# A change to a kernel

A Trainium2 kernel in Tile. Each change is traced through the code before it is run; then its result is given, and at the end why.

## The inputs

From the reference program:

~~~python
D_MODEL = 1024
BATCH = 1
SEQ = 2048
DEPTH = 1
DEC_BATCH = 8
DEC_SEQ = 16
PAST_LEN = 2048
CHUNK = 64
Q_BLOCK = 128
N_MEM = 256
H_FOX = 8
DH_FOX = 64
H_RET = 4
DK_RET = 128
DV_RET = 256
H_MEM = 4
DH_MEM = 128
W_FOX = H_FOX * DH_FOX
W_RET_QK = H_RET * DK_RET
W_RET_V = H_RET * DV_RET
W_MEM = H_MEM * DH_MEM
N_BRANCH = 3
D_IN = 4 * W_FOX + H_FOX + 2 * W_RET_QK + 2 * W_RET_V + 2 * W_MEM + N_BRANCH * D_MODEL
FORGET_BIAS = 3.0
ROPE_BASE = 10000.0
EPS = 1e-6
kernel_name = 'hybrid_fox_retention_memory_stream_step'
_drawn_inputs = setup_inputs
def setup_inputs(seed: int = 0) -> dict:
    key = jax.random.key(seed)
    ks = jax.random.split(key, 24)
    f32 = jnp.float32
    def nrm(k, shape, scale):
        return jax.random.normal(k, shape, f32) * scale
    return {
        'x_prompt': nrm(ks[0], (BATCH, SEQ, D_MODEL), 1.0),
        'x_sample': nrm(ks[1], (DEC_BATCH, DEC_SEQ, D_MODEL), 1.0),
        'mem_prompt': nrm(ks[2], (BATCH, N_MEM, D_MODEL), 1.0),
        'cache_fox_k': nrm(ks[3], (DEPTH, DEC_BATCH, PAST_LEN, H_FOX, DH_FOX), 1.0),
        'cache_fox_v': nrm(ks[4], (DEPTH, DEC_BATCH, PAST_LEN, H_FOX, DH_FOX), 1.0),
        'cache_fox_logf': jax.nn.log_sigmoid(FORGET_BIAS + nrm(ks[5], (DEPTH, DEC_BATCH, PAST_LEN, H_FOX), 1.0)),
        'state_ret': nrm(ks[6], (DEPTH, DEC_BATCH, H_RET, DK_RET, DV_RET), 0.5),
        'cache_mem_k': nrm(ks[7], (DEPTH, DEC_BATCH, N_MEM, H_MEM, DH_MEM), 1.0),
        'cache_mem_v': nrm(ks[8], (DEPTH, DEC_BATCH, N_MEM, H_MEM, DH_MEM), 1.0),
        'g_norm': 1.0 + nrm(ks[9], (DEPTH, D_MODEL), 0.02),
        'g_mem_norm': 1.0 + nrm(ks[10], (DEPTH, D_MODEL), 0.02),
        'w_in': nrm(ks[11], (DEPTH, D_MODEL, D_IN), D_MODEL ** -0.5),
        'b_f': FORGET_BIAS + nrm(ks[12], (DEPTH, H_FOX), 0.1),
        'b_merge': nrm(ks[13], (DEPTH, N_BRANCH * D_MODEL), 0.02),
        'g_fox_q': 1.0 + nrm(ks[14], (DEPTH, DH_FOX), 0.02),
        'g_fox_k': 1.0 + nrm(ks[15], (DEPTH, DH_FOX), 0.02),
        'g_mem_q': 1.0 + nrm(ks[16], (DEPTH, DH_MEM), 0.02),
        'g_mem_k': 1.0 + nrm(ks[17], (DEPTH, DH_MEM), 0.02),
        'w_mem_kv': nrm(ks[18], (DEPTH, D_MODEL, 2 * W_MEM), D_MODEL ** -0.5),
        'w_p_fox': nrm(ks[19], (DEPTH, W_FOX, D_MODEL), W_FOX ** -0.5),
        'w_p_ret': nrm(ks[20], (DEPTH, W_RET_V, D_MODEL), W_RET_V ** -0.5),
        'w_p_mem': nrm(ks[21], (DEPTH, W_MEM, D_MODEL), W_MEM ** -0.5),
        'w_out': nrm(ks[22], (DEPTH, D_MODEL, D_MODEL), D_MODEL ** -0.5),
    }
def setup_inputs(seed=0):
    import zlib
    import numpy as np
    out = dict(_drawn_inputs(seed))
    spreads = {}
    factors = {'cache_fox_logf': 17.244,
     'g_mem_norm': 2.919,
     'b_merge': 8.0,
     'g_fox_q': 24.06,
     'g_fox_k': 9.161,
     'g_mem_q': 8.0,
     'g_mem_k': 2.909}
    for name, (base, spread) in spreads.items():
        noise = np.random.default_rng([zlib.crc32(name.encode()), seed]).standard_normal(out[name].shape)
        drawn = base * np.exp(spread * noise) if base else spread * noise
        out[name] = __import__('jax').numpy.asarray(drawn.astype(out[name].dtype))
    for name, factor in factors.items():
        out[name] = (out[name] * factor).astype(out[name].dtype)
    return out
~~~

## The kernel

This version passes the check below. Parts that the changes do not touch are left out, as marked.

~~~python
from contextlib import ExitStack
import numpy as np
import concourse.bass as bass
import concourse.tile as tile
from concourse import mybir
from concourse._compat import with_exitstack
F32 = mybir.dt.float32
F32R = mybir.dt.float32r
BF16 = mybir.dt.bfloat16
I32 = mybir.dt.int32
AF = mybir.ActivationFunctionType
ALU = mybir.AluOpType
# ... lines 13 to 15 left out
P = 128
D = 1024
EPS = 1e-6
SEQ = 2048
NB, TS = 8, 16
# ... lines 21 to 27 left out
SAMPLE = 16
THIRDS = [((0, 1, 2), (3, 4, 5)), ((6, 7, 8), (9, 10, 11)), ((12, 13), (14, 15))]
OUT_W = {2: 256, 3: 512, 4: 512}
# ... lines 31 to 35 left out
def _consts():
# ... lines 37 to 54 left out
    half = 64
# ... lines 56 to 62 left out
def body(ctx: ExitStack, tc: tile.TileContext, a, o, stop=99):
    nc = tc.nc
    V, S, G, T = nc.vector, nc.scalar, nc.gpsimd, nc.tensor
    S.preload_act_table_set("exp_and_others")
    cp = ctx.enter_context(tc.tile_pool(name="const", bufs=1))
    sp = ctx.enter_context(tc.tile_pool(name="small", bufs=3))
    dr = ctx.enter_context(tc.tile_pool(name="dram", bufs=1, space=DRAM))
    ps = {}
    def psum_pools(stack, **bufs):
        ps.clear()
        for n, k in bufs.items():
            ps[n] = stack.enter_context(tc.tile_pool(name="ps_" + n, bufs=k, space=PSUM))
    def psum_more(stack, side, **bufs):
        for n, k in bufs.items():
            ps[n] = stack.enter_context(tc.tile_pool(name="ps_" + n, bufs=k, space=PSUM, side=side))
    banks = []
    def pmm():
        n = banks.pop(0)
        banks.append(n)
        return ps[n].tile([P, 512], F32, name=n)
    def ptp(dt=F32):
        return ps["tp"].tile([P, 512], dt, name="tp")
# ... lines 85 to 90 left out
    def pdt(dt=F32):
        return ps["tp"].tile([P, 512], dt, name="tp")
# ... lines 93 to 110 left out
    def constants():
# ... lines 112 to 116 left out
        nc.sync.dma_start(gq, a["g_fox_q"].partition_broadcast(P))
        V.tensor_scalar(gq, gq, 0.125, None, ALU.mult)
        nc.sync.dma_start(gk, a["g_fox_k"].partition_broadcast(P))
        nc.sync.dma_start(gmq, a["g_mem_q"].partition_broadcast(P))
        nc.sync.dma_start(gmk, a["g_mem_k"].partition_broadcast(P))
        nc.sync.dma_start(bfb, a["b_f"].partition_broadcast(P))
# ... lines 123 to 150 left out
    def f32(t):
        return t.bitcast(F32)
    def dma(out, in_):
        nc.sync.dma_start(out, in_)
    def rsqrt(ms, n, scale):
        v = sp.tile([P, 16], F32, name="rs_v")[:, :n]
        y = sp.tile([P, 16], F32, name="rs_y")[:, :n]
        t = sp.tile([P, 16], F32, name="rs_t")[:, :n]
        V.tensor_scalar(v, ms, scale, EPS, ALU.mult, ALU.add)
        V.tensor_scalar(y.bitcast(I32), v.bitcast(I32), -0.5, 1597463007.0, ALU.mult, ALU.add)
        for _ in range(3):
            V.tensor_tensor(t, y, y, ALU.mult)
            V.scalar_tensor_tensor(t, t, -0.5, v, ALU.mult, ALU.mult)
            V.scalar_tensor_tensor(y, t, 1.5, y, ALU.add, ALU.mult)
        return y
    def split(h, l, src, eng=None):
        if eng is None:
            S.copy(h, src)
        else:
            eng.tensor_copy(h, src)
        V.tensor_tensor(l, src, f32(h), ALU.subtract)
    def wload_plain(wp, src, chunks, cols, eng=None):
        wh = wp.tile([P, 2048], F32R, name="wh")
        wl = wp.tile([P, 2048], F32R, name="wl")
        n = chunks * cols
        whv = wh[:, :n].rearrange("p (c n) -> p c n", n=cols)
        wlv = wl[:, :n].rearrange("p (c n) -> p c n", n=cols)
        sv = src.rearrange("(c p) n -> p c n", p=P)
        hc = chunks // 2
        for i in range(2):
            raw = wp.tile([P, 1024], F32, name="wraw")
            rv = raw[:, :hc * cols].rearrange("p (c n) -> p c n", n=cols)
            dma(rv, sv[:, i * hc:(i + 1) * hc])
            S.copy(whv[:, i * hc:(i + 1) * hc], rv)
            (eng if eng and i else V).tensor_tensor(wlv[:, i * hc:(i + 1) * hc], rv, f32(whv[:, i * hc:(i + 1) * hc]), ALU.subtract)
        return whv, wlv
    def mm3(out, lh, ll, rh, rl, first, last):
        T.matmul(out, lh, rh, start=first, stop=False)
        T.matmul(out, lh, rl, start=False, stop=False)
        T.matmul(out, ll, rh, start=False, stop=last)
    A11, A12, A22, S1, S2, S3, S4 = range(7)
    B11, B21, B22, T1, T2, T3, T4 = range(7)
    BLOCKS = {B11: (0, 0), B21: (1, 0), B22: (1, 1)}
    WR, WO, RAW = 5, 5, 4
    def projection(hp, wp, pw):
        ho = [[hp.tile([P, 4, 384], F32R, name=f"ho{k}{i}") for i in range(2)] for k in range(7)]
        def norm(srcs, gt, start=None):
            n = len(srcs)
            ms = sp.tile([P, 2], F32, name="n_ms")
            xs = [pw.tile([P, D], F32, name="x") for _ in srcs]
            for x, src in zip(xs, srcs):
                dma(x, src)
            if start:
                start()
            for i, x in enumerate(xs):
                z = pw.tile([P, D], BF16, name="hll")
                S.activation(z, x, AF.Square, accum_out=ms[:, i:i + 1])
            r = rsqrt(ms[:, :n], n, 1.0 / D)
            for i, x in enumerate(xs):
                V.scalar_tensor_tensor(x, x, r[:, i:i + 1], gt, ALU.mult, ALU.mult)
            return xs
        def xT(x, half):
            p = ptp()
            for j in range(4):
                c = 4 * half + j
                T.transpose(p[:, j * P:(j + 1) * P], x[:, c * P:(c + 1) * P], ident)
            return p.rearrange("p (c t) -> p c t", t=P)
        def put(k, cs, src, eng=None):
            h, l = ho[k][0][:, :, cs], ho[k][1][:, :, cs]
            S.copy(h, src)
            (eng or V).tensor_tensor(l, src, f32(h), ALU.subtract)
        def a_sums(p11, p21, p12, p22, cs, w):
            def tmp(nm):
                return pw.tile([P, 512], F32, name=nm).rearrange("p (c t) -> p c t", c=4)[:, :, :w]
            a11, a21, s = tmp("hlh"), tmp("hll"), tmp("hlh")
            b = p11()
            S.copy(a11, b)
            put(A11, cs, b)
            b = p21()
            S.copy(a21, b)
            b = p22()
            V.tensor_tensor(s, b, a21, ALU.add)
            put(A22, cs, b)
            G.tensor_tensor(a21, a11, a21, ALU.subtract)
            put(S1, cs, s)
            G.tensor_tensor(s, s, a11, ALU.subtract)
            put(S3, cs, a21, G)
            put(S2, cs, s)
            b = p12()
# ... lines 240 to 250 stand in the diff
                S.copy(v[half], xT(x, half))
            a_sums(lambda: v[0][:, :, :64], lambda: v[0][:, :, 64:], lambda: v[1][:, :, :64], lambda: v[1][:, :, 64:],
# ... lines 253 to 274 stand in the diff
                        t = block(*BLOCKS[k])
                    else:
                        t = raw()
                        dma(t, sums[k])
                    yield put_w(t, V)
                return
            r = {k: block(*BLOCKS[k]) for k in (B11, B21)}
            r12, r22 = block(0, 1), block(1, 1)
            def total(k, out, x, y, op):
                G.tensor_tensor(out, x, y, op)
                if sums:
                    dma(sums[k], out)
                return out
            yield put_w(r[B11], V)
            t3 = total(T3, raw(), r22, r12, ALU.subtract)
            t1 = total(T1, r12, r12, r[B11], ALU.subtract)
            t2 = total(T2, r[B11], r[B11], t3, ALU.add)
            yield put_w(r[B21], V)
            yield put_w(t2, V)
            t4 = total(T4, r[B21], r[B21], t2, ALU.subtract)
            yield put_w(t1, V)
            yield put_w(t3, G)
            yield put_w(r22, V)
            yield put_w(t4, G)
        def bank(n, w):
            return ps[n].tile([P, 512], F32, name=n)[:, :w]
        def prod(out, lh, ll, rh, rl, first, last):
            for c in range(4):
                T.matmul(out, lh(c), rh(c), start=first and c == 0, stop=False, skip_group_check=True)
                T.matmul(out, lh(c), rl(c), start=False, stop=False, skip_group_check=True)
                T.matmul(out, ll(c), rh(c), start=False, stop=last and c == 3, skip_group_check=True)
        def unit(mm, w, sink):
            t = {}
            def keep(nm):
                t[nm] = pw.tile([P, 384], F32, name="kp", bufs=6)[:, :w]
                S.copy(t[nm], t["a"])
            def p0():
                t["a"] = bank("a", w)
                mm(t["a"], A11, 0, True, False)
                keep("c1")
            def p1():
                b = bank("b", w)
                mm(b, A12, 1, True, True)
                sink(0, 0, b, t["c1"])
            def p2():
                mm(t["a"], S2, 2, False, False)
                keep("u2")
            def p3():
                t["c"] = bank("b", w)
                mm(t["c"], S1, 3, True, False)
            def p4():
                mm(t["a"], S3, 4, False, False)
                keep("u3")
                sink(1, 1, t["c"], t["u3"])
            def p5():
                mm(t["c"], S4, 5, False, True)
                sink(0, 1, t["c"], t["u2"])
            def p6():
                mm(t["a"], A22, 6, False, True)
                sink(1, 0, t["a"], None)
            return [p0, p1, p2, p3, p4, p5, p6]
        def natural(i, ops, w, done):
            t = {}
            cs = slice(i * P, (i + 1) * P)
            def mm(out, ka, k, first, last):
                prod(out, lambda c: ho[ka][0][:, c, cs], lambda c: ho[ka][1][:, c, cs],
                     lambda c: ops[k][0][:, c], lambda c: ops[k][1][:, c], first, last)
            def sink(r, n, in0, in1):
                if "raw" not in t:
                    t["raw"] = pw.tile([P, 1040], F32, name="raw", bufs=RAW)[:, :4 * w].rearrange("p (t n) -> p t n", t=2)
                d = t["raw"][:, r, n * w:(n + 1) * w]
                if in1 is None:
                    S.copy(d, in0)
                else:
                    V.tensor_tensor(d, in0, in1, ALU.add)
            return unit(mm, w, sink), lambda: done(t["raw"])
        def natural_sample(ops, w, done):
            t = {}
            cs = slice(256, 384)
            def mm(out, ka, k, first, last):
                prod(out, lambda c: ho[ka][0][:, c, cs], lambda c: ho[ka][1][:, c, cs],
                     lambda c: ops[k][0][:, c], lambda c: ops[k][1][:, c], first, last)
            def p0():
                t["a"] = bank("a", w)
                mm(t["a"], A11, 0, True, False)
                t["c1"] = pw.tile([P, 384], F32, name="kp", bufs=6)[:, :w]
                S.copy(t["c1"], t["a"])
            def p1():
                b = bank("b", w)
                mm(b, A12, 1, True, True)
                t["raw"] = pw.tile([P, 1040], F32, name="raw", bufs=RAW)
                V.tensor_tensor(t["raw"][:, :w], b, t["c1"], ALU.add)
            def p3():
                mm(t["a"], A11, 3, False, False)
            def p5():
                mm(t["a"], A12, 5, False, True)
                S.copy(t["raw"][:, w:2 * w], t["a"])
            return [p0, p1, None, p3, None, p5, None], lambda: done(t["raw"][:, :2 * w].unsqueeze(1))
        def rows(dst, ts, w, c0=0):
            v = dst[:, c0:c0 + w].rearrange("(s p) c -> p s c", p=P)
            return v[:, ts[0]:ts[0] + 1] if len(ts) == 1 else v[:, ts[0]:ts[1] + 1:ts[1] - ts[0]]
        def out_rows(name, ts, w):
            if ts[0] == SAMPLE:
                return o[name + "_s"].unsqueeze(1)
            return rows(o[name + "_p"], ts, w)
        def headnorm(raw, n, nh, dh, gt):
            flat = raw[:, :n * 512]
            sq = pw.tile([P, 1024], F32, name="x")
            S.activation(sq[:, :n * 512], flat, AF.Square)
            k = n * nh
            ms = sp.tile([P, 16], F32, name="hn_ms")[:, :k]
            V.tensor_reduce(ms, sq[:, :n * 512].rearrange("p (k d) -> p k d", d=dh), AX.X, ALU.add)
            r = rsqrt(ms, k, 1.0 / dh)
            r3 = flat.rearrange("p (k d) -> p k d", d=dh)
            G.tensor_tensor(r3, r3, gt.unsqueeze(1).broadcast_to([P, k, dh]), ALU.mult)
            V.tensor_tensor(r3, r3, r.unsqueeze(2).broadcast_to([P, k, dh]), ALU.mult)
        def store_T(raw, n, ts, dH, dL):
            for i in range(n):
# ... lines 393 to 395 left out
                h = pw.tile([P, 512], F32R, name="hlh")
                l = pw.tile([P, 512], F32R, name="hll")
# ... lines 398 to 401 left out
        later = []
        clock = [0]
        def put_off(g):
            later.append((clock[0] + 3, g))
        def n512(raw, n):
            return raw.rearrange("p t n -> p (t n)")
        def do_qk(which, gt, dH, dL):
            def f(raw, n, ts):
                headnorm(n512(raw, n), n, 8, 64, gt)
# ... lines 411 to 417 left out
        def do_v(raw, n, ts):
            dma(out_rows("fv", ts, 512), raw[:, :, :512])
            for i in range(n):
                vt = pw.tile([P, 1024], F32R, name="x").rearrange("p (h d) -> p h d", h=8)
                r3 = raw[:, i, :512].rearrange("p (h d) -> p h d", d=64)
                S.copy(vt[:, :, :64], r3)
                V.tensor_tensor(vt[:, :, 64:], r3, f32(vt)[:, :, :64], ALU.subtract)
                dma(f32(vhl)[ts[i] * P:(ts[i] + 1) * P], f32(vt))
                V.tensor_tensor(zf[:, ts[i]], raw[:, i, 512:520], bfb, ALU.add)
        def do_rope(which, dst):
            def f(raw, n, ts):
                flat = n512(raw, n)
                if which == "k":
                    so = K_KS + (4 if ts[0] == SAMPLE else 0)
                    x4 = flat.rearrange("p (t h d) -> p t h d", t=n, h=4)
                    G.tensor_tensor(x4, x4, kc[:, so:so + 4].unsqueeze(1).unsqueeze(3).broadcast_to([P, n, 4, P]), ALU.mult)
                rt = pw.tile([P, 2, 192], F32, name="hll")[:, :n]
                dma(rt, rows(a["rope"], ts, 192))
                rb = pw.tile([P, 1024], F32, name="x")[:, :n * 512]
                b5 = rb.rearrange("p (s h k d) -> p s h k d", s=n, k=2, d=64)
                x5 = flat.rearrange("p (s h k d) -> p s h k d", s=n, k=2, d=64)
                for k in range(2):
                    G.tensor_tensor(b5[:, :, :, k], x5[:, :, :, 1 - k],
# ... lines 441 to 443 left out
                V.tensor_tensor(flat, flat, rb, ALU.add)
                dma(rows(dst, ts, 512), raw)
            return f
        def do_rv(gi):
            def f(raw, n, ts):
                dma(rows(rvd, ts, 512, gi * 512), raw)
            return f
        def do_rg(gi):
            def f(raw, n, ts):
                flat = n512(raw, n)
                t = pw.tile([P, 1024], F32, name="x")[:, :n * 512]
                S.activation(t, flat, AF.Tanh, scale=0.5)
                V.scalar_tensor_tensor(flat, t, 1.0, flat, ALU.add, ALU.mult)
                dma(rows(rgd, ts, 512, gi * 512), raw)
            return f
        def tgroup(ops, third, evac):
            N = 320 if len(third[0]) == 2 else 384
            units = []
            for f in range(2):
                fs = slice(f * P, (f + 1) * P)
                def mm(out, ka, k, first, last, fs=fs):
                    prod(out, lambda c: ops[k][0][:, c, fs], lambda c: ops[k][1][:, c, fs],
                         lambda c: ho[ka][0][:, c, :N], lambda c: ho[ka][1][:, c, :N], first, last)
                units.append((unit(mm, N, lambda t, n, in0, in1, f=f: evac(in0, in1, n * 256 + f * P, third, t)), None))
            return units
        def store_f(dst, r0, third, t, tile_):
            m = len(third[t]) * P
            c = third[t][0] * P
            dma(dst[r0:r0 + P, c:c + m], tile_[:, :m])
# ... lines 473 to 486 stand in the diff
                store_f(dst, r0, third, t, th)
            return ev
# ... lines 489 to 495 stand in the diff
                else:
                    V.tensor_tensor(z, in0, in1, ALU.add)
                    S.activation(z, z, AF.Tanh, scale=0.5, bias=bm[:, fc:fc + 1])
                store_f(gtd, gi * 512 + r0, third, t, z)
            return ev
        gn = pw.tile([P, D], F32, name="gn", bufs=1)
        def do_mk(raw, n, ts):
            headnorm(n512(raw, n), n, 4, 128, gmk)
            dma(rows(o["mk_p"], ts, 512), raw)
            put_off(lambda: store_T(raw, n, ts, mkH, mkL))
        def do_mv(raw, n, ts):
            dma(rows(o["mv_p"], ts, 512), raw)
            dma(rows(mvd, ts, 512), raw)
        win = a["w_in"]
        nat = {
            "fk": (C_FK, do_qk("k", gk, ktH, ktL)), "fq": (C_FQ, do_qk("q", gq, qtH, qtL)), "fv": (C_FV, do_v),
            "rk": (C_RK, do_rope("k", rkd)), "rq": (C_RQ, do_rope("q", rqd)),
            "rv0": (C_RV, do_rv(0)), "rv1": (C_RV + 512, do_rv(1)), "rg0": (C_RG, do_rg(0)), "rg1": (C_RG + 512, do_rg(1)),
            "mq": (C_MQ, do_mq),
        }
        fm = {"fg": (C_FG, silu_evac(fgd)), "mg": (C_MG, silu_evac(mgd))}
        for g6 in range(6):
            fm[f"gl{g6}"] = (C_GL + g6 * 512, gate_evac(g6))
        order = ["rv0", "fk", "gl0", "fq", "gl1", "fv", "gl2", "rk", "gl3", "rq", "gl4", "mq", "gl5", "mg", "fg", "rg0", "rg1", "rv1"]
# ... lines 520 to 548 stand in the diff
                    u = [natural(i, ops, w, fn_of(fn, 2, ts)) for i, ts in enumerate(tp)]
# ... lines 550 to 596 stand in the diff
    psum_pools(stage, a=3, b=3, tp=2)
    with tc.tile_pool(name="hp", bufs=1) as hp, tc.tile_pool(name="w", bufs=2) as wp, tc.tile_pool(name="pw", bufs=2) as pw:
        projection(hp, wp, pw)
    stage.close()
    def forget(fp):
        w = NSLOT * 8
        zz = zf.rearrange("p s h -> p (s h)")
        def st(nm):
            return fp.tile([P, NSLOT * 8], F32, name=nm)
        e, u, wv, w2, q = st("ls_e"), st("ls_u"), st("ls_w"), st("ls_w2"), st("ls_q")
        V.scalar_tensor_tensor(u, zz, -1.0, zz, ALU.mult, ALU.max)
        S.activation(e, u, AF.Exp, scale=-1.0)
        V.tensor_scalar(u, e, 2.0, None, ALU.add)
        V.reciprocal(u, u)
# ... lines 611 to 613 left out
        for j in range(7, 0, -1):
            V.scalar_tensor_tensor(q, q, 1.0 / (2 * j + 1), w2, ALU.add, ALU.mult)
        V.scalar_tensor_tensor(q, q, 1.0, wv, ALU.add, ALU.mult)
        lf = fp.tile([P, NSLOT, 8], F32, name="lf")
        V.tensor_scalar(u, zz, 0.0, None, ALU.min)
        V.scalar_tensor_tensor(lf.rearrange("p s h -> p (s h)"), q, -2.0, u, ALU.mult, ALU.add)
        dma(o["logf_p"].rearrange("(s p) h -> p s h", p=P), lf[:, :16])
        V.tensor_copy(lfs, lf[:, SAMPLE])
        dma(o["logf_s"], lfs)
        dma(lfd, lfs)
        def row(nm, dt=F32):
            return fp.tile([8, SEQ], dt, name=nm)
        yield
        one = row("ra", F32R)
        G.memset(f32(one), 1.0)
# ... lines 629 to 632 left out
        for i in range(16):
# ... lines 634 to 636 left out
            if i % 4 == 3:
                S.copy(lr[:, (i // 4) * 512:(i // 4 + 1) * 512], p[:8, :])
        yield
        V.tensor_tensor_scan(cr, lr, lr, 0.0, ALU.add, ALU.bypass)
        ch = row("ra", F32R)
        S.copy(ch, cr)
        V.tensor_tensor(cl, cr, f32(ch), ALU.subtract)
        dma(f32(crq)[:, 0], f32(ch))
        dma(f32(crq)[:, 1], f32(cl))
        for r, t, nm in ((2, ch, "rb"), (3, cl, "rc")):
            ng = row(nm, F32R)
# ... lines 648 to 650 left out
    def wave(units, skew=1):
        live, units, step = [], list(units), 0
        while live or units:
            if units and step % skew == 0:
                live.append(units.pop(0))
            step += 1
            for u in list(live):
                try:
                    next(u)
                except StopIteration:
                    live.remove(u)
            yield
    def paced(g, n, total):
        for _ in g:
            yield total / n
    def weave(*streams):
        live = [[g, 0.0, n] for g, n in streams]
        while live:
            s = min(live, key=lambda v: v[1] / v[2])
            try:
                s[1] += next(s[0]) or 1
            except StopIteration:
# ... lines 673 to 685 left out
    def ret_parts(rw, q, k, v):
# ... lines 687 to 690 left out
        for src, dst in ((q, qt), (k, kt)):
            p = ptp()
            for h in range(4):
                T.transpose(p[:, h * P:(h + 1) * P], src[:, h * P:(h + 1) * P], ident)
            S.copy(dst, p)
        S.copy(qh, qt)
        G.tensor_tensor(ql, qt, f32(qh), ALU.subtract)
        knh = rw.tile([P, 512], F32R, name="knh")
        knl = rw.tile([P, 512], F32R, name="knl")
        S.copy(knh, k)
        G.tensor_tensor(knl, k, f32(knh), ALU.subtract)
        vh = rw.tile([P, 1024], F32R, name="vh")
        vl = rw.tile([P, 1024], F32R, name="vl")
        S.copy(vh, v)
        G.tensor_tensor(vl, v, f32(vh), ALU.subtract)
        return qt, kt, qh, ql, knh, knl, vh, vl
    def ret_scores(rw, qt, kt, mask, nm="sm"):
        sc = prm()
        for h in range(4):
            c = slice(h * P, (h + 1) * P)
            T.matmul(sc[:, c], kt[:, c], qt[:, c], start=True, stop=True)
        sm = rw.tile([P, 512], F32, name=nm, bufs=1)
        V.tensor_tensor(sm, sc, mask, ALU.mult)
        smh = rw.tile([P, 512], F32R, name="smh")
        sml = rw.tile([P, 512], F32R, name="sml")
        S.copy(smh, sm)
# ... lines 717 to 732 stand in the diff
            hc = slice(h * 256, (h + 1) * 256)
            G.tensor_scalar(g[:, hc], g[:, hc], sa[:, h:h + 1], 0.5, ALU.mult, ALU.mult)
            V.scalar_tensor_tensor(y[:, hc], ob[:, h], mv[:, h, 0:1], g[:, hc], ALU.subtract, ALU.mult)
        return y
    def ret_store(rw, y, t):
        for k2 in range(2):
            p = ptp()
            for j in range(4):
                c = 4 * k2 + j
                T.transpose(p[:, j * P:(j + 1) * P], y[:, c * P:(c + 1) * P], ident)
            yt = rw.tile([P, 4, P], F32, name="yt")
            S.copy(yt, p.rearrange("p (c t) -> p c t", t=P))
            dma(ind[512 + k2 * 512:512 + (k2 + 1) * 512, t * P:(t + 1) * P].rearrange("(c p) t -> p c t", p=P), yt)
    def retention(rp, rw):
        cur = [None, None, None]
        mask = rp.tile([P, 512], F32, name="rmask")
        def unit(t):
# ... lines 750 to 758 left out
            for h2 in range(2):
# ... lines 760 to 767 left out
                S.copy(ob[:, 2 * h2:2 * h2 + 2], op.rearrange("p (h v) -> p h v", h=2))
            sn = rw.tile([P, 4, 256], F32, name="st")
            for h2 in range(2):
# ... lines 771 to 777 left out
                if t:
                    for i in range(2):
                        h = 2 * h2 + i
                        V.scalar_tensor_tensor(sn[:, h], so[:, h], GAMMA[h] ** P, u[:, i], ALU.mult, ALU.add)
                else:
                    S.copy(sn[:, hs], u)
# ... lines 784 to 794 left out
        def sample():
            q, k, v, g = ret_load(rw, SAMPLE)
# ... lines 797 to 803 left out
            for z in zs:
                G.memset(f32(z), 0.0)
            yield
            ob = rw.tile([P, 4, 256], F32, name="ob")
            for h2 in range(2):
# ... lines 809 to 815 left out
                if h2:
                    for z in zs:
                        for b in (NB - 2, NB - 1):
                            G.memset(f32(z)[:, b % 2, :, b * TS:(b + 1) * TS], 0.0)
                for b in range(NB):
                    bs = slice(b * TS, (b + 1) * TS)
# ... lines 822 to 826 left out
                    G.tensor_tensor(s0, s0, gpb[:, hs], ALU.mult)
                    zb = [z[:, b % 2] for z in zs]
                    for z, src in zip(zb, (qh, ql)):
                        if b >= 2:
                            V.memset(f32(z)[:, :, (b - 2) * TS:(b - 1) * TS], 0.0)
                        V.tensor_copy(z[:, :, bs], f32(src).rearrange("p (h l) -> p h l", h=4)[:, hs, bs])
                    zk = rw.tile([P, 2, 256], F32R, name="kt")
                    for z, src in ((zk[:, 0], knh), (zk[:, 1], knl)):
                        V.tensor_scalar(z, f32(src)[:, h2 * 256:(h2 + 1) * 256], kc[:, K_BM + b:K_BM + b + 1], None, ALU.mult)
# ... lines 836 to 844 left out
                    V.tensor_tensor(sn, up.rearrange("p (h v) -> p h v", h=2), s0, ALU.add)
                    dma(o["ret_state_s"][b][hs].rearrange("h k v -> k h v"), sn)
                    yield
                S.copy(ob[:, hs], op.rearrange("p (h v) -> p h v", h=2))
            y = ret_norm(rw, ob, g, kc[:, K_DQ + 4:K_DQ + 8])
            yield
            ret_store(rw, y, SAMPLE)
        yield from wave([unit(t) for t in range(16)] + [sample()])
    def chunks(n):
        out, k = [], 0
        while n - k > 0:
            r = n - k
            w = min(r, 512)
            out.append((k, w))
            k += w
        return out
    def softmax_scale(nmx, l, f, nq, ncx, name):
# ... lines 862 to 864 left out
        nm = sp.tile([P, 2], F32, name=name + "nm")[:, :nq]
        V.tensor_reduce(nm, nmx, AX.X, ALU.min)
        V.tensor_tensor(f, nm.unsqueeze(2).broadcast_to([P, nq, ncx]), nmx, ALU.subtract)
        S.activation(f, f, AF.Exp)
        V.tensor_tensor(l, l, f, ALU.mult)
        V.tensor_reduce(nm, l, AX.X, ALU.add)
        V.reciprocal(nm, nm)
        V.tensor_tensor(f, f, nm.unsqueeze(2).broadcast_to([P, nq, ncx]), ALU.mult)
# ... lines 873 to 884 left out
    def load_k(pool, h, c):
        r = slice(h * 64, (h + 1) * 64)
        cs = slice(c * 512, (c + 1) * 512)
        ka = pool.tile([P, 512], F32R, name="ka")
        kb = pool.tile([68, 512], F32R, name="kb")
        vv = pool.tile([P, 4, P], F32R, name="vv")
        dma(f32(ka)[0:64], f32(ktH)[r, cs])
        dma(f32(ka)[64:128], f32(ktH)[r, cs])
        dma(f32(kb)[0:64], f32(ktL)[r, cs])
# ... lines 894 to 896 left out
    def fox(f0, fp, fw):
        kvs = {}
        nk, nq = [1], [0]
        def scores(h, b, st):
# ... lines 901 to 919 left out
            for ci in range(ncx):
                for j in range(2):
# ... lines 922 to 924 left out
                    last = ci == ncx - 1
                    ka, kb, _ = kv[ci]
# ... lines 927 to 940 left out
        def values(h, b, st):
# ... lines 942 to 948 left out
            def prep(k2):
                p = ptp()
                pv = p.rearrange("p (k t) -> p k t", k=2)
                ph = fw.tile([P, 2, 256], F32R, name="ph", bufs=5)
                pl = fw.tile([P, 2, 256], F32R, name="pl", bufs=5)
                for kk in range(2):
                    for j in range(2):
                        if k2 == b and kk == 1 and j == 0:
                            continue
                        T.transpose(pv[:, kk, j * P:(j + 1) * P], pts[j][2 * k2 + kk], ident)
                if k2 == b:
                    split(ph[:, 0], pl[:, 0], pv[:, 0])
                    split(ph[:, 1, P:], pl[:, 1, P:], pv[:, 1, P:])
                else:
                    split(ph, pl, pv)
                return ph, pl
# ... lines 965 to 978 left out
            bs = slice(base, base + 64)
# ... lines 980 to 996 left out
    def decode_fox(dp, dw):
# ... lines 998 to 1012 left out
        tp = dp.tile([P, P], F32, name="sufm")
# ... lines 1014 to 1042 left out
        for i in range(2):
            pair = [dp.tile([P, 4, 160], F32R, name=f"qb{i}{k}") for k in range(2)]
# ... lines 1045 to 1047 left out
        def unit(b):
# ... lines 1049 to 1054 left out
            cs = dw.tile([P, 16, 8], F32, name="cs")
# ... lines 1056 to 1072 left out
            for ci in range(5):
# ... lines 1074 to 1090 left out
                else:
                    w = 16
                    bs = slice(b * TS, (b + 1) * TS)
# ... lines 1094 to 1145 left out
            for g4 in range(4):
                c0 = 96 * g4 - 32 * (g4 % 2)
                T.matmul(p[:, c0:c0 + 64], os[:, g4 * P:(g4 + 1) * P], sumid, start=True, stop=True)
            pv = p[:, :384].rearrange("p (g c) -> p g c", g=4)
            bs = slice(b * TS, (b + 1) * TS)
# ... lines 1151 to 1153 left out
        yield from wave([unit(b) for b in range(NB)], 5)
        dma(ind[0:512, sl0].rearrange("(g p) t -> p g t", p=P), oT)
    def mem_prompt(dp, dw):
# ... lines 1157 to 1203 left out
        yield from wave([unit(b, h) for b in range(8) for h in range(4)])
    def decode_mem(dp, dw):
# ... lines 1206 to 1217 left out
        def unit(b):
            bs = slice(b * TS, (b + 1) * TS)
# ... lines 1220 to 1277 left out
        yield from wave([unit(b) for b in range(NB)])
# ... lines 1279 to 1286 left out
        for _ in g:
            pass
    def pools(stack, side, *names):
        return [stack.enter_context(tc.tile_pool(name=n, bufs=k, side=side)) for n, k in names]
    def out_block(b, n, wp, ip, op, ow, weng):
# ... lines 1292 to 1301 left out
        for dc in range(8):
            wH, wL = wload_plain(wp, a["w_p"][dc], 16, P, weng)
            gt = ow.tile([P, 3, OUT_W[n]], F32, name="gt")
# ... lines 1305 to 1318 left out
        for gi in range(4):
            wH, wL = wload_plain(wp, a["w_out"][:, gi * 256:(gi + 1) * 256], 8, 256, weng)
            cc = slice(gi * 256, (gi + 1) * 256)
            for i in range(n):
                t = b + i
                if t == SAMPLE:
                    xs, ys = a["x_sample"][:, cc], o["y_s"][:, cc]
                else:
                    xs, ys = a["x_prompt"][t * P:(t + 1) * P, cc], o["y_p"][t * P:(t + 1) * P, cc]
# ... lines 1328 to 1335 left out
    with ExitStack() as st3:
        wout = []
        def lane_left():
# ... lines 1339 to 1354 left out
            with ExitStack() as st:
                po, pw = pools(st, "left", ("op", 1), ("ow", 2))
# ... lines 1357 to 1370 left out
        psum_pools(st3, tp=3)
        run(weave((lane_right(), 1), (lane_left(), 1)))
        ip, = pools(st3, "right", ("oi", 1))
        po, pw = pools(st3, "left", ("op", 1), ("ow", 2))
# ... lines 1375 to 1414 left out
~~~

## The check

Each version is built for the chip and then run in the instruction-level simulator with its race detector on. The run must end, and the outputs must be finite and agree with the reference within bounds. A version can fail by a data race, a semaphore race, a deadlock, NaN or inf, wrong values, a read of memory that it has not written, or a refusal by the build. The simulator fills memory that was never written with NaN and refuses most reads of bytes that still belong to an earlier tile. Tile gives a tile its slot at its first write; tiles of one tag take their slots in the order in which the code first writes them, while other ready work may be reordered; a deadlock over slots is found when the kernel is built.

## Change 1, to the kernel above

~~~diff
--- before.py
+++ after.py
@@ -240,11 +240,46 @@
             put(A12, cs, b)
             V.tensor_tensor(s, b, s, ALU.subtract)
             put(S4, cs, s, G)
+        def scaled(tag, srcs, r, j, gt):
+            xs = [pw.tile([P, D], F32, name=tag) for _ in srcs]
+            for i, (x, src) in enumerate(zip(xs, srcs)):
+                dma(x, src)
+                V.scalar_tensor_tensor(x, x, r[:, j + i:j + i + 1], gt, ALU.mult, ALU.mult)
+            return xs
+        def a_parts(x1, x2, cs):
+            def tmp(nm):
+                return pw.tile([P, 512], F32, name=nm).rearrange("p (c t) -> p c t", c=4)
+            b = xT(x1, 0)
+            a11 = tmp("hlh")
+            S.copy(a11, b)
+            put(A11, cs, b)
+            yield
+            put(A12, cs, xT(x1, 1))
+            yield
+            b = xT(x2, 0)
+            a21 = tmp("hll")
+            S.copy(a21, b)
+            b = xT(x2, 1)
+            s1 = tmp("hlh")
+            V.tensor_tensor(s1, b, a21, ALU.add)
+            s2 = tmp("hll")
+            G.tensor_tensor(s2, s1, a11, ALU.subtract)
+            put(S2, cs, s2)
+            yield
+            put(S1, cs, s1)
+            G.tensor_tensor(a21, a11, a21, ALU.subtract)
+            yield
+            put(S3, cs, a21)
+            yield
+            V.tensor_tensor(s1, xT(x1, 1), s2, ALU.subtract)
+            put(S4, cs, s1)
+            yield
+            put(A22, cs, xT(x2, 1))
+            yield
         def norm_pair(src1, src2, gt, i, start=None):
             x1, x2 = norm([src1, src2], gt, start)
             a_sums(lambda: xT(x1, 0), lambda: xT(x2, 0), lambda: xT(x1, 1), lambda: xT(x2, 1), slice(i * P, (i + 1) * P), P)
-        def norm_sample(gt):
-            x, = norm([a["x_sample"]], gt)
+        def sample_parts(x):
             xs = pw.tile([P, 1024], F32, name="x").rearrange("p (k c t) -> p k c t", k=2, c=4)
             v = [xs[:, 0], xs[:, 1]]
             for half in range(2):
@@ -253,22 +288,56 @@
                    slice(256, 320), 64)
             put(A11, slice(320, 384), v[0][:, :, 64:])
             put(A12, slice(320, 384), v[1][:, :, 64:])
+        M21 = S1
+        def mem_parts(x1, x2):
+            cs = slice(0, P)
+            put(A11, cs, xT(x1, 0))
+            yield
+            put(A12, cs, xT(x1, 1))
+            yield
+            yield
+            put(M21, cs, xT(x2, 0))
+            yield
+            yield
+            yield
+            put(A22, cs, xT(x2, 1))
+            yield
+        def mem_product(src, c0, done):
+            d = pw.tile([P, 1040], F32, name="raw", bufs=RAW)[:, :1024].rearrange("p (t n) -> p t n", t=2)
+            cs = slice(0, P)
+            for nh in range(2):
+                banks_ = [bank("a", 256), bank("b", 256)]
+                for dh in range(2):
+                    w = plain(src, c0, dh, nh)
+                    for r, ka in enumerate(((A11, A12), (M21, A22))):
+                        k = ka[dh]
+                        prod(banks_[r], lambda c: ho[k][0][:, c, cs], lambda c: ho[k][1][:, c, cs],
+                             lambda c: w[0][:, c], lambda c: w[1][:, c], dh == 0, dh == 1)
+                S.copy(d[:, 0, nh * 256:(nh + 1) * 256], banks_[0])
+                V.tensor_copy(d[:, 1, nh * 256:(nh + 1) * 256], banks_[1])
+            done(d)
+        def wraw(w):
+            return wp.tile([P, 4, 260], F32, name="wr", bufs=WR)[:, :, :w]
+        def wblock(src, c0, w, dh, nh):
+            t = wraw(w)
+            dma(t, src[dh * 512:(dh + 1) * 512, c0 + nh * w:c0 + (nh + 1) * w].rearrange("(c p) n -> p c n", p=P))
+            return t
+        def wsplit(t, w, eng):
+            h = wp.tile([P, 4, 260], F32R, name="wh", bufs=WO)[:, :, :w]
+            l = wp.tile([P, 4, 260], F32R, name="wl", bufs=WO)[:, :, :w]
+            if eng is G:
+                G.tensor_scalar(h, t, 1.0, 1.0, ALU.mult, ALU.mult)
+            else:
+                S.copy(h, t)
+            eng.tensor_tensor(l, t, f32(h), ALU.subtract)
+            return h, l
         def operands(src, c0, w, sums, first):
             def raw():
-                return wp.tile([P, 4, 260], F32, name="wr", bufs=WR)[:, :, :w]
+                return wraw(w)
             def block(dh, nh):
-                t = raw()
-                dma(t, src[dh * 512:(dh + 1) * 512, c0 + nh * w:c0 + (nh + 1) * w].rearrange("(c p) n -> p c n", p=P))
-                return t
+                return wblock(src, c0, w, dh, nh)
             def put_w(t, eng):
-                h = wp.tile([P, 4, 260], F32R, name="wh", bufs=WO)[:, :, :w]
-                l = wp.tile([P, 4, 260], F32R, name="wl", bufs=WO)[:, :, :w]
-                if eng is G:
-                    G.tensor_scalar(h, t, 1.0, 1.0, ALU.mult, ALU.mult)
-                else:
-                    S.copy(h, t)
-                eng.tensor_tensor(l, t, f32(h), ALU.subtract)
-                return h, l
+                return wsplit(t, w, eng)
             if not first:
                 for k in (B11, B21, T2, T1, T3, B22, T4):
                     if k in BLOCKS:
@@ -473,14 +542,18 @@
             if len(third[0]) == 2:
                 c = SAMPLE * P + 64 * t
                 dma(dst[r0:r0 + P, c:c + 64], tile_[:, m:m + 64])
+        half = []
+        def gz(w):
+            if not half:
+                t = pw.tile([P, D], F32, name="gz")
+                half.extend((t[:, 512:], t[:, :512]))
+            return half.pop()[:, :w]
         def silu_evac(dst):
             def ev(in0, in1, r0, third, t):
                 w = in0.shape[-1]
-                z = pw.tile([P, 384], F32, name="gz", bufs=4)[:, :w]
-                th = pw.tile([P, 384], F32, name="gz", bufs=4)[:, :w]
-                if in1 is None:
-                    z = in0
-                else:
+                th = gz(w)
+                z = in0 if in1 is None else gz(w)
+                if in1 is not None:
                     V.tensor_tensor(z, in0, in1, ALU.add)
                 S.activation(th, z, AF.Tanh, scale=0.5)
                 V.scalar_tensor_tensor(th, th, 1.0, z, ALU.add, ALU.mult)
@@ -489,7 +562,7 @@
         def gate_evac(gi):
             def ev(in0, in1, r0, third, t):
                 w = in0.shape[-1]
-                z = pw.tile([P, 384], F32, name="gz", bufs=4)[:, :w]
+                z = gz(w)
                 fc = 4 * gi + r0 // P
                 if in1 is None:
                     S.activation(z, in0, AF.Tanh, scale=0.5, bias=bm[:, fc:fc + 1])
@@ -520,29 +593,38 @@
         def start():
             dma(ident, a["consts"][:, :P])
             dma(gn, a["g_norm"].partition_broadcast(P))
+        def tokens(t):
+            return a["x_sample"] if t == SAMPLE else a["x_prompt"][t * P:(t + 1) * P]
         def prep(i, pair):
-            norm_pair(*[a["x_prompt"][t * P:(t + 1) * P] for t in pair], gn, i, start if 0 in pair else None)
-        def prep_mem():
-            gm = pw.tile([P, D], F32, name="gn", bufs=1)
-            dma(gm, a["g_mem_norm"].partition_broadcast(P))
-            norm_pair(a["mem_prompt"][:P], a["mem_prompt"][P:], gm, 0)
+            norm_pair(*[tokens(t) for t in pair], gn, i, start if 0 in pair else None)
         def fn_of(fn, n, ts):
             return lambda raw: fn(raw, n, ts)
+        nexts = []
+        for third in THIRDS[1:]:
+            nexts.append([tokens(t) for pair in zip(*third) for t in pair] + ([tokens(SAMPLE)] if len(third[0]) == 2 else []))
+        nexts.append([a["mem_prompt"][:P], a["mem_prompt"][P:]])
+        roots = [pw.tile([P, 8], F32, name="nx_r", bufs=1), pw.tile([P, 8], F32, name="nx_s", bufs=1)]
+        msq = pw.tile([P, 8], F32, name="nx_ms", bufs=1)
+        def stats(ti, gi):
+            srcs = nexts[ti]
+            if 1 <= gi <= len(srcs):
+                x = pw.tile([P, D], F32, name="x")
+                dma(x, srcs[gi - 1])
+                z = pw.tile([P, D], BF16, name="hll")
+                S.activation(z, x, AF.Square, accum_out=msq[:, gi - 1:gi])
+            elif gi == len(srcs) + 2:
+                n = len(srcs)
+                V.tensor_copy(roots[ti % 2][:, :n], rsqrt(msq[:, :n], n, 1.0 / D))
         groups = []
         kept = {g: {k: dr.tile([P, 4, 260 if g == "fv" else 256], F32, name=f"sum_{g}{k}") for k in (T1, T2, T3, T4)} for g in order}
-        for third in THIRDS:
+        for ti, third in enumerate(THIRDS):
             tp = list(zip(*third))
             for gi, g in enumerate(order):
                 w = 260 if g == "fv" else 256
                 sums = kept[g]
-                preps = {}
-                if gi == 0:
-                    preps = {i: (lambda i=i, pair=pair: prep(i, pair)) for i, pair in enumerate(tp)}
-                    if len(third[0]) == 2:
-                        preps[2] = lambda: norm_sample(gn)
                 if g in fm:
                     c0, ev = fm[g]
-                    groups.append((win, c0, w, sums, third[0][0] == 0, lambda ops, third=third, ev=ev: tgroup(ops, third, ev), preps))
+                    groups.append((win, c0, w, sums, ti == 0, lambda ops, third=third, ev=ev: tgroup(ops, third, ev), ti, gi))
                     continue
                 c0, fn = nat[g]
                 def make(ops, tp=tp, fn=fn, w=w, third=third):
@@ -550,47 +632,114 @@
                     if len(third[0]) == 2:
                         u.append(natural_sample(ops, w, fn_of(fn, 1, (SAMPLE,))))
                     return u
-                groups.append((win, c0, w, sums, third[0][0] == 0, make, preps))
-        for gi, fn in enumerate((do_mk, do_mv)):
-            groups.append((a["w_mem_kv"], gi * 512, 256, None, True, lambda ops, fn=fn: [natural(0, ops, 256, fn_of(fn, 2, (0, 1)))],
-                           {} if gi else {0: prep_mem}))
+                groups.append((win, c0, w, sums, ti == 0, make, ti, gi))
         ready = []
+        mem = [(gi, nh, dh) for gi in range(2) for nh in range(2) for dh in range(2)]
         def supply():
-            for src, c0, w, sums, first, _, _ in groups:
+            for src, c0, w, sums, first, *_ in groups:
                 for p in operands(src, c0, w, sums, first):
                     ready.append(p)
                     yield
+            for gi, nh, dh in mem:
+                ready.append(wsplit(wblock(a["w_mem_kv"], gi * 512, 256, dh, nh), 256, V))
+                yield
         feed = supply()
-        used = 0
-        for n, (*_, make, preps) in enumerate(groups):
+        used = [0]
+        def take():
+            while len(ready) < used[0] + WO:
+                if next(feed, StopIteration) is StopIteration:
+                    break
+            used[0] += 1
+            return ready[used[0] - 1]
+        def plain(src, c0, dh, nh):
+            return take()
+        def tick():
+            clock[0] += 1
+            if later and later[0][0] <= clock[0]:
+                later.pop(0)[1]()
+        last = len(order) - 1
+        lag = (0, 1, 3)
+        for make, ti, gi in [g[5:] for g in groups]:
             ops = [None] * 7
             units = make(ops)
             nu = len(units)
-            if preps:
+            todo = {}
+            if gi == 0 and ti == 0:
                 steps = [(d - i, i) for d in range(7 + nu - 1) for i in range(nu) if 0 <= d - i < 7]
+                for i, pair in enumerate(zip(*THIRDS[0])):
+                    todo.setdefault(steps.index((0, i)), []).append(lambda i=i, pair=pair: prep(i, pair))
+            elif gi == 0:
+                steps = [(d - lag[i], i) for d in range(7 + lag[nu - 1]) for i in reversed(range(nu)) if 0 <= d - lag[i] < 7]
+                third, r = THIRDS[ti], roots[(ti - 1) % 2]
+                pairs = list(zip(*third))
+                def at(i, ahead, k, fn):
+                    todo.setdefault(max(0, steps.index((k, i)) - ahead), []).append(fn)
+                for n in (0, 0, 1, 1, 2):
+                    todo.setdefault(n, []).append(lambda g=second: next(g))
+                if nu == 3 and len(pairs) == 3:
+                    third_ = {}
+                    def begin(pairs=pairs, r=r):
+                        third_["g"] = a_parts(*scaled("x", [tokens(t) for t in pairs[2]], r, 4, gn), slice(256, 384))
+                    todo.setdefault(0, []).append(begin)
+                    for k in range(7):
+                        at(2, 2, k, lambda: next(third_["g"]))
+                else:
+                    def begin(r=r):
+                        third_x.extend(scaled("x", [tokens(SAMPLE)], r, 4, gn))
+                    third_x = []
+                    todo.setdefault(0, []).append(begin)
+                    at(2, 2, 0, lambda: sample_parts(third_x[0]))
             else:
                 steps = [(k, i) for k in range(7) for i in range(nu)]
-            for k, i in steps:
-                if k == 0 and i in preps:
-                    preps[i]()
-                    if n == 0 and i == 0:
+            if gi == last:
+                r = roots[ti % 2]
+                if ti < 2:
+                    pairs = list(zip(*THIRDS[ti + 1]))
+                    src = [[tokens(t) for t in p] for p in pairs]
+                    nx = {}
+                    def begin(src=src, r=r):
+                        nx[0] = a_parts(*scaled("x", src[0], r, 0, gn), slice(0, P))
+                        nx[1] = scaled("gz", src[1], r, 2, gn)
+                    def begin1():
+                        nx[2] = a_parts(*nx[1], slice(P, 2 * P))
+                        next(nx[2])
+                        next(nx[2])
+                    todo.setdefault(0, []).append(begin)
+                    for k in range(7):
+                        todo.setdefault(steps.index((k, 0)) + 1, []).append(lambda: next(nx[0]))
+                    todo.setdefault(steps.index((6, 1)) + 1, []).append(begin1)
+                else:
+                    nx = {}
+                    def begin(r=r):
+                        gm = pw.tile([P, D], F32, name="gn", bufs=1)
+                        dma(gm, a["g_mem_norm"].partition_broadcast(P))
+                        nx[0] = mem_parts(*scaled("x", nexts[2], r, 0, gm))
+                    todo.setdefault(0, []).append(begin)
+                    for k in range(7):
+                        todo.setdefault(steps.index((k, 0)) + 1, []).append(lambda: next(nx[0]))
+            seen = 0
+            for n, (k, i) in enumerate(steps):
+                for fn in todo.get(n, ()):
+                    fn()
+                    if gi == 0 and ti == 0 and n == 0:
                         next(feed)
                         constants()
                 if ops[k] is None:
-                    while len(ready) < used + WO:
-                        if next(feed, StopIteration) is StopIteration:
-                            break
-                    ops[k] = ready[used]
-                    used += 1
+                    ops[k] = take()
+                if n == 1:
+                    stats(ti, gi)
                 run_ = units[i][0][k]
                 if run_:
                     run_()
                 if i == nu - 1:
-                    clock[0] += 1
-                    if later and later[0][0] <= clock[0]:
-                        later.pop(0)[1]()
+                    tick()
                 if k == 6 and units[i][1]:
                     units[i][1]()
+            if gi == last and ti < 2:
+                second = nx[2]
+        for gi, fn in enumerate((do_mk, do_mv)):
+            mem_product(a["w_mem_kv"], gi * 512, fn_of(fn, 2, (0, 1)))
+            tick()
         while later:
             later.pop(0)[1]()
     stage = ExitStack()
@@ -717,16 +866,16 @@
         G.tensor_tensor(sml, sm, f32(smh), ALU.subtract)
         return smh, sml
     def ret_norm(rw, ob, g, dq, nm="y"):
-        bs = sp.tile([P, 4, 6], F32, name="bs")
-        mv = sp.tile([P, 4, 2], F32, name="mv")
+        bs = rw.tile([P, 4, 6], F32, name="bs")
+        mv = rw.tile([P, 4, 2], F32, name="mv")
         for h in range(4):
             V.bn_stats(bs[:, h], ob[:, h])
             V.bn_aggr(mv[:, h], bs[:, h])
-        v2 = sp.tile([P, 4], F32, name="gv")
+        v2 = rw.tile([P, 4], F32, name="gv")
         V.tensor_tensor(v2, mv[:, :, 1], dq, ALU.mult)
         V.tensor_tensor(v2, v2, dq, ALU.mult)
         r = rsqrt(v2, 4, 1.0)
-        sa = sp.tile([P, 4], F32, name="gsa")
+        sa = rw.tile([P, 4], F32, name="gsa")
         V.tensor_tensor(sa, r, dq, ALU.mult)
         y = rw.tile([P, 1024], F32, name=nm)
         for h in range(4):
~~~

### Trace

1. The hunks, in order.
   - `scaled` and `a_parts` are new: tags `x` or `gz`, `hlh`, `hll` and PSUM `tp`. They write `ho` slices in seven yielded steps. `norm_sample` becomes `sample_parts(x)`.
   - `mem_parts` and `mem_product` are new, with banks `a`/`b` and tag `raw`. `wraw`, `wblock` and `wsplit` are factored out of `operands`.
   - `gz` goes from four [P,384] tiles to two [P,D] tiles handed out in halves.
   - `stats`, `roots` and `msq` are new. The driver has new `steps`, `todo`, `take` and `tick`.
   - `ret_norm` moves `bs`, `mv`, `gv`, `gsa` from `sp` to `rw`.

2. `a_parts` arithmetic. `s1` = x2 lower + x2 upper = A21+A22, and `s2` = s1−a11. `a21` becomes a11−a21 for S3, and `s1` becomes A12−s2 for S4. This matches `a_sums`. `put(S1, cs, s1)` stands before the overwrite of `s1`, and Tile orders the two by access history; `put(S2, cs, s2)` and S4 both only read `s2`. Each vector operation has at most one PSUM input: `V.tensor_tensor(s1, b, a21, ...)` has `b` in PSUM and `a21` in SBUF. The G operations read SBUF only, as the Trainium skill's PSUM page requires.

3. Are `ho` slices overwritten before unit 0 has used them? At `gi == last` (`rv1`) nu=3 and `steps` has 21 entries, with (k,0) at 3k. The k-th `next(nx[0])` runs at 3k+1: 1, 4, ..., 19. The units consume A11, A12, S2, S1, S3, S4, A22 for k=0..6, and the generator writes A11, A12, S2, S1, S3, S4, A22 in the same order. Each write to columns 0:128 follows unit 0's read in code, and `rv1` reads only its own `cs`. `begin1` runs at 20, after (6,1), and writes columns 128:256 of A11 and A12. Unit 1 has finished there, so nothing is lost.

4. Are the next third's slices written in time? With `lag = (0, 1, 3)` the list begins (0,0),(0,1),(1,0),(1,1),(2,0),(0,2),(2,1),(3,0),(1,2). `second` gets nexts at n=0,0,1,1,2: S2, S1, S3, S4, A22. With two in `begin1` that is 7 for 7 yields. Unit 1 first reads S2 at index 6. For unit 2, (k,2) lies at 5,8,11,14,17,19,20, so the writes come at 3,6,9,12,15,17,18, each ahead of its read. In the last third `sample_parts` runs at 3, before 5.

5. Can slots of `x`, `hlh`, `hll` deadlock, each with two? `nx[0]` holds its two `x` until steps 16 and 19. `stats` takes `x` only for 1 ≤ gi ≤ 6, so not in `rv1` or `rv0`, and `do_rv` takes no `x`. The following `begin` takes two more, after those are spent. In the last third one `x` holds the sample and one holds `xs`. For `hlh` the order is a11, s1, a11', s1'. The first a11 is last read by the S3 subtraction, before `begin1`; second's tiles end at n=2, before third_'s first next at 3. Deferred `store_T` work is put off by 3 ticks, and a group of seven k gives seven ticks, so nothing from `mq` (gi 11) is pending at gi 17.

6. Can a leftover half of `gz` trap a slot? A unit sinks four times, one of them with `in1` None. `silu_evac` takes 7 halves per unit, 14 per group; `gate_evac` takes 4, 8 per group. Per third: 2·14+6·8 = 76, even, so `half` is empty before `scaled("gz", ...)`. Both tiles end by n=2 of the next third, while the first later `gz` is at `gl0` (gi 2). Widths of 320 and 384 fit in 512. Two slots suffice within a sink, since only the two newest tiles are in use and the older is released by its store.

7. Does the lag strand weight slots? `take` for ops[k] emits pieces to k+4, and piece k+4 reuses the slot of k−1, which unit 2 still reads later in code. Unit 0 needs piece k in the slot of k−5; unit 2 uses piece k−5 at d = k−2, earlier than d = k. Unit 2 depends on `third_`, and each piece waits only for a slot that is last read earlier in the step list than the piece's own first use, so no cycle forms; the blocked copies merely wait.

8. PSUM and `kp`. Three `a` banks serve three units. The `b` sequence b0, b1, c0, b2, c1, c2 over three slots finds b0 freed before b2, b1 before c1 and b2 before c2. The seventh `kp` reuses c1_0, freed at index 2. The `tp` tiles are read within the step that makes them, so they never pile up.

9. `stats` indices. `nexts[ti]` lists pair by pair, so columns 0–1, 2–3, 4–5 match `j` = 0, 2, 4, and the sample is column 4. Six sources are squared at gi 1..6 and rooted at gi 8; five at gi 7; the two memory rows at gi 4. All columns read are written first. `roots[0]` is rewritten at ti=2, after its last read at ti=1, gi 0. `msq` has its old reads before its new writes.

10. Memory branch. `M21 = S1` is written on the fourth next, step 10, after (3,0). A22 comes on the seventh. Row 0 uses (A11, A12) and row 1 (S1, A22), indexed by `dh`, so each output is lower half plus upper half. The list `mem` is in (gi, nh, dh) order, as the loops call `plain`. The accumulation starts only at dh 0, c 0, and the two groups sit in separate banks, so neither clears the other's bits. `gm` reuses `gn` after its last reader in `begin` of the last third. `d` is fully written by four copies before `done`. At most one `raw` is kept by `put_off`, which leaves three.

11. Space. `gz` grows 6144 to 8192 and three small tiles add 96, while `sp` loses four tags of three slots. Printed pools: hp 14·6144 = 86016; wp 5·3·4160 = 62400; pw 8192+4096+4096+9216+16640+4096+8192+96 = 54624. The sum is 203040 of about 212,800, leaving about 9,800 for const and `sp`. The const allocations are on lines left out, so the total cannot be formed.

12. `ret_norm` in `rw`: all four tiles are written and last read inside the call, so fewer slots can only wait. Whether an unseen `rw` tag has the same name, or `rw` lacks the room, is on left-out lines.

13. Forecast: no printed step yields a fault. The riskiest new access is the early overwrite of `ho` during `rv1`; `steps.index((k, 0)) + 1` closes it by placing each write after unit 0's read. What remains is the unseen const space. A pass is expected.

Verdict before the run: it passes the check (chance of passing: 81 in 100).

### Result

The version passed the check. It also gave the right result on a Trainium2 chip.

## Why change 1 passed

A near version deadlocked:

~~~text
DeadlockException: Deadlock detected!
Tile gn_17973 (needed by I-17974, InstDMACopy from kernel.py::154) is waiting for a slot of tag 'gn' (without tag= or offset=, a tile's tag is its name) of pool 'pw' (bufs=1); all of that tag's slots are held by gn_130.
Tile x_6994 (needed by I-6995, InstDMACopy from kernel.py::154) is waiting for a slot of tag 'x' (without tag= or offset=, a tile's tag is its name) of pool 'pw' (bufs=2); all of that tag's slots are held by x_6536, x_6537.
[cut]
~~~

From that version to this one:

~~~diff
--- before.py
+++ after.py
@@ -660,6 +660,4 @@
         last = len(order) - 1
         lag = (0, 1, 3)
-        gm = None
-        first_parts = None
         for make, ti, gi in [g[5:] for g in groups]:
             ops = [None] * 7
@@ -677,6 +675,6 @@
                 def at(i, ahead, k, fn):
                     todo.setdefault(max(0, steps.index((k, i)) - ahead), []).append(fn)
-                for k in range(2, 7):
-                    at(1, 3, k, lambda g=second: next(g))
+                for n in (0, 0, 1, 1, 2):
+                    todo.setdefault(n, []).append(lambda g=second: next(g))
                 if nu == 3 and len(pairs) == 3:
                     third_ = {}
@@ -685,5 +683,5 @@
                     todo.setdefault(0, []).append(begin)
                     for k in range(7):
-                        at(2, 4, k, lambda: next(third_["g"]))
+                        at(2, 2, k, lambda: next(third_["g"]))
                 else:
                     def begin(r=r):
@@ -691,5 +689,5 @@
                     third_x = []
                     todo.setdefault(0, []).append(begin)
-                    at(2, 3, 0, lambda: sample_parts(third_x[0]))
+                    at(2, 2, 0, lambda: sample_parts(third_x[0]))
             else:
                 steps = [(k, i) for k in range(7) for i in range(nu)]
@@ -705,4 +703,5 @@
                     def begin1():
                         nx[2] = a_parts(*nx[1], slice(P, 2 * P))
+                        next(nx[2])
                         next(nx[2])
                     todo.setdefault(0, []).append(begin)
@@ -738,5 +737,4 @@
                     units[i][1]()
             if gi == last and ti < 2:
-                next(nx[2])
                 second = nx[2]
         for gi, fn in enumerate((do_mk, do_mv)):
~~~

The tightest place is tag `hlh` in `pw`, with two slots. `a_parts` holds `a11` until `G.tensor_tensor(a21, a11, a21, ...)` and writes `s1` to a second `hlh` tile before that. So two generators that both write their `a11` before either writes its `s1` cannot finish. The passing code drains `second` with `for n in (0, 0, 1, 1, 2)`, and `at(2, 2, k, ...)` gives `third_` its first step at index 3.

The near version put `third_` at indices 1, 4, 7, 10, 13, 15, 16 and the rest of `second` at 3, 6, 9, 12, 15. First writes to `hlh` then came as second's `a11`, third's `a11`, second's `s1`. The two `a11` fill both slots. Second's `a11` is freed only after `s2`, which needs `s1`; third's `a11` is freed only after its own `s1`, which comes later under the tag. That is a cycle.

The message names `x` and `gn`, and the rest is cut. Likely `x_6536` and `x_6537` are the two tiles `third_` loads, which its stuck steps never release, and the `gn` wait is downstream. The rule, that tiles of a tag take slots in code order at first write, comes from the check's text. In the near version the sample variant, at index 2 (3 in the passing code), had the same crossing: its two `hlh` tiles came between second's `a11` and `s1` (not run).

The trace in hindsight. Step 5 decided it: "second's tiles end at n=2 before third_'s first next at 3" is the very order the near version lacked. Step 4's indices (3, 6, 9, 12, 15, 17, 18 for unit 2) recount correctly, as do the 76 halves and 203040 bytes. Steps 11 and 12 rested on left-out lines; the pass settles that const and `rw` have the room, and that no `rw` tag clashes harmfully.

To carry over. When software-pipelined generators share a two-slot tag and each holds one tile while first-writing another, list the first writes in code order and check that the first tiles of both do not come before the second tile of either; here it was enough that one generator has released its tiles before the next starts.
